# A change to a kernel

A Trainium2 kernel in Tile. Each change is traced through the code before it is run; then its result is given, and at the end why.

## The inputs

From the reference program:

~~~python
D_MODEL = 1024
BATCH = 1
SEQ = 512
DEPTH = 1
D_CONV = 512
CONV_GROUPS = 8
CONV_WIDTH = 3
HG_HEADS = 4
HG_KD = 128
HG_VD = 128
D_HG = HG_HEADS * HG_KD
D_MIX = D_CONV + D_HG
D_IN = 3 * D_CONV + 4 * D_HG
CHUNK = 32
PEER_HEADS = 8
N_KEYS = 128
N_EXPERTS = N_KEYS * N_KEYS
D_QUERY = 256
HALF_Q = D_QUERY // 2
PEER_TOPK = 16
TOKEN_BLOCK = 128
EPS = 1e-6
kernel_name = "hymba_conv_hgrn2_peer_block"
_drawn_inputs = setup_inputs
def setup_inputs(seed: int = 0) -> dict:
    key = jax.random.key(seed)
    ks = jax.random.split(key, 16)
    f32 = jnp.float32
    nrm = lambda k, shp: jax.random.normal(k, shp, f32)
    return {
        "x": nrm(ks[0], (BATCH, SEQ, D_MODEL)),
        "norm_mix": 1.0 + 0.02 * nrm(ks[1], (DEPTH, D_MODEL)),
        "w_in": nrm(ks[2], (DEPTH, D_MODEL, D_IN)) * D_MODEL ** -0.5,
        "conv_w": nrm(ks[3], (DEPTH, CONV_WIDTH, D_CONV)) * CONV_WIDTH ** -0.5,
        "conv_gain": 1.0 + 0.02 * nrm(ks[4], (DEPTH, D_CONV)),
        "hg_lb_logits": 0.1 * nrm(ks[5], (DEPTH + 1, D_HG)),
        "hg_gain": 1.0 + 0.02 * nrm(ks[6], (DEPTH, HG_VD)),
        "w_out": nrm(ks[7], (DEPTH, D_MIX, D_MODEL)) * D_MIX ** -0.5,
        "norm_ffn": 1.0 + 0.02 * nrm(ks[8], (DEPTH, D_MODEL)),
        "peer_wq": nrm(ks[9], (DEPTH, D_MODEL, PEER_HEADS * D_QUERY)) * D_MODEL ** -0.5,
        "peer_keys": nrm(ks[10], (DEPTH, PEER_HEADS, 2, N_KEYS, HALF_Q)) * HALF_Q ** -0.5,
        "peer_u": nrm(ks[11], (DEPTH, N_EXPERTS, D_MODEL)) * D_MODEL ** -0.5,
        "peer_v": nrm(ks[12], (DEPTH, N_EXPERTS, D_MODEL)) * PEER_HEADS ** -0.5,
        "norm_f": 1.0 + 0.02 * nrm(ks[13], (D_MODEL,)),
    }
def setup_inputs(seed=0):
    import zlib
    import numpy as np
    out = dict(_drawn_inputs(seed))
    spreads = {}
    factors = {'conv_gain': 8.456,
     'hg_lb_logits': 5.408,
     'hg_gain': 12.493,
     'norm_ffn': 8.644,
     'norm_f': 7.547}
    for name, (base, spread) in spreads.items():
        noise = np.random.default_rng([zlib.crc32(name.encode()), seed]).standard_normal(out[name].shape)
        drawn = base * np.exp(spread * noise) if base else spread * noise
        out[name] = __import__('jax').numpy.asarray(drawn.astype(out[name].dtype))
    for name, factor in factors.items():
        out[name] = (out[name] * factor).astype(out[name].dtype)
    return out
~~~

## The kernel

This version passes the check below.

~~~python
from contextlib import ExitStack
import numpy as np
import concourse.bacc as bacc
import concourse.bass as bass
import concourse.tile as tile
from concourse import mybir
from concourse.bass_utils import run_bass_kernel_spmd
F32 = mybir.dt.float32
F32R = mybir.dt.float32r
F16 = mybir.dt.float16
I32 = mybir.dt.int32
U32 = mybir.dt.uint32
AF = mybir.ActivationFunctionType
OP = mybir.AluOpType
AX = mybir.AxisListType
PSUM = bass.MemoryType.PSUM
DRAM = bass.MemoryType.DRAM
P = 128
T = 512
D = 1024
ND = D // P
NB = T // P
H = 8
NHP = 2 * H
K = 16
NK = 128
HG = 4
CH = 32
TD = T - P
EPS = 1e-6
QS = 128.0 ** -0.5
GSC = 2.0 ** 14
LOWEST = -3.4028234e38
SPILL = 64
LAG = 3
TAIL = 4
EARLY = 40
PACE = (2.2, 1.0)
E0POS = 0
OFFU = 16
OFFV = 16
GQ = 'scalar'
LQ = 'scalar'
STARTS = (16, 24, 29, 33, 36, 38, 40)
STEPS = (16, 8, 5, 4, 3, 2, 2)
NCAND = 50
OORD = (0, 2, 3, 1)
PRM = dict(norm_mix=0, conv_w=8, conv_gain=20, lb=24, hg_gain=32)
NPRM = 33
def body(ctx, tc, a):
    nc = tc.nc
    V, S, G, PE = nc.vector, nc.scalar, nc.gpsimd, nc.tensor
    def sb(name, bufs=1, **kw):
        return ctx.enter_context(tc.tile_pool(name=name, bufs=bufs, **kw))
    cst = sb("cst")
    hp = sb("hp")
    ws = sb("ws", 4)
    sm = sb("sm", 2)
    dr = sb("dr", space=DRAM)
    psA = sb("psA", 2, space=PSUM)
    def const(name, shape, dt=F32):
        return cst.tile(shape, dt, name=name)
    prm = const("prm", [P, NPRM])
    ident = const("ident", [P, P])
    maskc = const("maskc", [P, P], I32)
    gmask = const("gmask", [P, 2])
    scanm = const("scanm", [P, T])
    ones = const("ones", [P, 2])
    def gain(nm, j):
        return prm[:, PRM[nm] + j:PRM[nm] + j + 1]
    def rstd_of(ms, scale, n, tag="r"):
        v = sm.tile([P, n], F32, tag=tag + "a", name="va")
        V.tensor_scalar(v, ms, scale, EPS, op0=OP.mult, op1=OP.add)
        s = sm.tile([P, n], F32, tag=tag + "s", name="vs")
        S.activation(s, v, AF.Sqrt)
        r = sm.tile([P, n], F32, tag=tag + "r", name="vr")
        V.reciprocal(r, s)
        q = sm.tile([P, n], F32, tag=tag + "q", name="vq")
        V.tensor_mul(q, v, r)
        V.scalar_tensor_tensor(q, r, -0.5, q, op0=OP.mult, op1=OP.mult)
        o = sm.tile([P, n], F32, tag=tag + "o", name="vo")
        V.scalar_tensor_tensor(o, q, 1.5, r, op0=OP.add, op1=OP.mult)
        return o
    def split(src):
        hi = ws.tile([P, D], F32R, tag="hi", name="whi")
        S.activation(hi, src, AF.Copy)
        lo = ws.tile([P, D], F32R, tag="lo", name="wlo")
        V.tensor_sub(lo, src, hi.bitcast(F32))
        return hi, lo
    def wunit(src):
        raw = ring[0]()
        nc.sync.dma_start(out=raw, in_=src)
        return split(raw)
    ring = [None]
    def raw_ring(pool, bufs):
        ring[0] = lambda: pool.tile([P, D], F32, tag="raw", name="wraw", bufs=bufs)
    def mm3(out, l, r, first, last):
        PE.matmul(out, l[0], r[0], start=first, stop=False)
        PE.matmul(out, l[0], r[1], start=False, stop=False)
        PE.matmul(out, l[1], r[0], start=False, stop=last)
    hT = (hp.tile([P, ND, T], F32R, tag="hi", name="hThi"), hp.tile([P, ND, T], F32R, tag="lo", name="hTlo"))
    x1d = dr.tile([NB, P, D], F32, name="x1d")
    h2d = dr.tile([P, D], F32, name="h2d")
    Gd = dr.tile([NK // 4, P, TD // CH, 4, CH], F32, name="Gd")
    Ad = dr.tile([SPILL, P, TD], F32, name="Ad")
    mp = sb("mp", 2)
    front = ExitStack()
    psM = front.enter_context(tc.tile_pool(name="psM", bufs=6, space=PSUM))
    raw_ring(front.enter_context(tc.tile_pool(name="rf", bufs=1)), 4)
    fp = front.enter_context(tc.tile_pool(name="fp", bufs=1))
    ft = front.enter_context(tc.tile_pool(name="ft", bufs=7))
    def ps():
        return psM.tile([P, T], F32, tag="m", name="pm")
    def tmp(n=T):
        return ft.tile([P, T + 4], F32, tag="t", name="tmp")[:, :n]
    def big(tag, shape, dt=F32):
        return fp.tile(shape, dt, tag=tag, name=tag)
    xT = [big(t, [P, 2, T]) for t in ("F", "K", "G", "E1")]
    for t, nm in ((prm, "prm"), (ident, "ident")):
        S.dma_start(out=t, in_=a[nm])
    wraw = []
    for i in range(4):
        nc.sync.dma_start(out=xT[i], in_=a["xt"][:, 2 * i:2 * i + 2, :])
        wraw.append(ring[0]())
        nc.sync.dma_start(out=wraw[i], in_=a["w_in"][16 + i])
    G.memset(ones, 1.0)
    def make_h(dc):
        t = xT[dc // 2][:, dc % 2, :]
        S.activation(hT[0][:, dc, :], t, AF.Copy, scale=gain("norm_mix", dc))
        V.scalar_tensor_tensor(hT[1][:, dc, :], t, gain("norm_mix", dc), hT[0][:, dc, :].bitcast(F32), op0=OP.mult,
                               op1=OP.subtract)
    def proj_mm(o, w, dc):
        sl = slice(dc * P, (dc + 1) * P)
        mm3(o, (w[0][:, sl], w[1][:, sl]), (hT[0][:, dc, :], hT[1][:, dc, :]), dc == 0, dc == ND - 1)
    def proj(unit):
        w = wunit(a["w_in"][unit])
        o = ps()
        for dc in range(ND):
            proj_mm(o, w, dc)
        return o
    wf = []
    for i in range(4):
        make_h(2 * i)
        make_h(2 * i + 1)
        wf.append(split(wraw[i]))
    for t, nm in ((scanm, "scanm"), (maskc, "maskc"), (gmask, "gmask")):
        S.dma_start(out=t, in_=a[nm])
    pf = [ps() for h in range(HG)]
    for r in range(7):
        for h in range(HG):
            dd = r - h
            if 0 <= dd < 4:
                for dc in (2 * dd, 2 * dd + 1):
                    proj_mm(pf[h], wf[h], dc)
    acc = big("E2", [P, 2, T])
    sq = big("Q", [P, 2, T])
    for i in range(4):
        S.activation(sq if i else acc, xT[i], AF.Square)
        if i:
            V.tensor_add(acc, acc, sq)
    V.tensor_add(acc[:, 0, :], acc[:, 0, :], acc[:, 1, :])
    pm = psA.tile([P, T], F32, tag="a", name="pms")
    for tb in range(NB):
        PE.matmul(pm[:, 2 * tb:2 * tb + 2], acc[:, 0, tb * P:(tb + 1) * P], ones, start=True, stop=True)
    rs = rstd_of(pm[:, 0:2 * NB], 1.0 / D, 2 * NB)
    pr = psA.tile([P, T], F32, tag="a", name="prs")
    for tb in range(NB):
        PE.matmul(pr[:, tb * P:(tb + 1) * P], rs[:, 2 * tb:2 * tb + 1].to_broadcast([P, P]), ident, start=True, stop=True)
    rb = big("rb", [P, T])
    S.activation(rb, pr, AF.Copy)
    rb2 = big("rb2", [P, T])
    V.tensor_mul(rb2, rb, rb)
    lbe = sm.tile([P, HG], F32, name="lbe", bufs=1)
    l0, l1 = prm[:, PRM["lb"]:PRM["lb"] + HG], prm[:, PRM["lb"] + HG:PRM["lb"] + 2 * HG]
    lmx = sm.tile([P, HG], F32, name="lmx", bufs=1)
    V.tensor_max(lmx, l0, l1)
    e0 = sm.tile([P, HG], F32, name="e0", bufs=1)
    e1 = sm.tile([P, HG], F32, name="e1", bufs=1)
    V.tensor_sub(e0, l0, lmx)
    V.tensor_sub(e1, l1, lmx)
    S.activation(e0, e0, AF.Exp)
    S.activation(e1, e1, AF.Exp)
    V.tensor_add(e1, e0, e1)
    V.reciprocal(e1, e1)
    V.tensor_mul(lbe, e0, e1)
    lom = sm.tile([P, HG], F32, name="lom", bufs=1)
    V.tensor_scalar(lom, lbe, -1.0, 1.0, op0=OP.mult, op1=OP.add)
    tF, tQ = big("F", [P, HG, T]), big("Q", [P, HG, T])
    for h in range(HG):
        V.tensor_mul(tF[:, h, :], pf[h], rb)
        S.activation(tF[:, h, :], tF[:, h, :], AF.Sigmoid)
        V.tensor_scalar(tF[:, h, :], tF[:, h, :], lom[:, h:h + 1], lbe[:, h:h + 1], op0=OP.mult, op1=OP.add)
    for h in range(HG):
        o = proj(12 + h)
        t = tmp()
        V.tensor_mul(tQ[:, h, :], o, rb)
        S.activation(t, tQ[:, h, :], AF.Sigmoid)
        V.scalar_tensor_tensor(tQ[:, h, :], tQ[:, h, :], QS, t, op0=OP.mult, op1=OP.mult)
    v = big("v", [P, NB, HG * P])
    vw = [wunit(a["w_v"][i]) for i in range(3)]
    pv = [ps() for _ in range(NB)]
    for i in range(4):
        w = vw[i] if i < 3 else wunit(a["w_v"][i])
        for tb in range(NB):
            for k in range(2):
                dc = 2 * i + k
                mm3(pv[tb], (hT[0][:, dc, tb * P:(tb + 1) * P], hT[1][:, dc, tb * P:(tb + 1) * P]),
                    (w[0][:, k * T:(k + 1) * T], w[1][:, k * T:(k + 1) * T]), dc == 0, dc == ND - 1)
    for tb in range(NB):
        S.activation(v[:, tb, :], pv[tb], AF.Copy, scale=rs[:, 2 * tb:2 * tb + 1])
    gs = big("gs", [P, HG, T])
    for h in range(HG):
        o = proj(24 + h)
        t = tmp()
        V.tensor_mul(gs[:, h, :], o, rb)
        S.activation(t, gs[:, h, :], AF.Sigmoid)
        V.scalar_tensor_tensor(gs[:, h, :], gs[:, h, :], gain("hg_gain", 0), t, op0=OP.mult, op1=OP.mult)
    tK, tG = big("K", [P, HG, T]), big("G", [P, HG, T])
    tE1, tE2 = big("E1", [P, HG, T]), big("E2", [P, HG, T])
    dec = sm.tile([P, HG, NB * 4], F32, name="dec", bufs=1)
    for h in range(HG):
        V.tensor_scalar(tK[:, h, :], tF[:, h, :], -1.0, 1.0, op0=OP.mult, op1=OP.add)
        S.activation(tF[:, h, :], tF[:, h, :], AF.Ln)
        V.tensor_tensor_scan(tG[:, h, :], scanm, tF[:, h, :], 0.0, op0=OP.mult, op1=OP.add)
    for h in range(HG):
        g3 = tG[:, h, :].rearrange("p (n c) -> p n c", c=CH)
        S.activation(tE1[:, h, :], tG[:, h, :], AF.Exp)
        S.activation(tE2[:, h, :], tG[:, h, :], AF.Exp, scale=-1.0)
        V.tensor_sub(tF[:, h, :].rearrange("p (n c) -> p n c", c=CH),
                     g3[:, :, CH - 1:CH].to_broadcast([P, T // CH, CH]), g3)
        S.activation(tF[:, h, :], tF[:, h, :], AF.Exp)
        V.tensor_copy(dec[:, h, :], tE1[:, h, :].rearrange("p (n c) -> p n c", c=CH)[:, :, CH - 1])
        V.tensor_mul(tQ[:, h, :], tQ[:, h, :], tE1[:, h, :])
        V.tensor_mul(tE2[:, h, :], tE2[:, h, :], tK[:, h, :])
        V.tensor_mul(tF[:, h, :], tF[:, h, :], tK[:, h, :])
    keT = big("K", [P, NB, HG * P])
    At = big("G", [P, NB, HG, P])
    G.memset(At, 0.0)
    mixT = (big("mhi", [P, ND, T], F32R), big("mlo", [P, ND, T], F32R))
    Sst = [tmp().rearrange("p (h c) -> p h c", h=HG)]
    G.memset(Sst[0], 0.0)
    osn = big("E1", [P, NB, HG, P])
    def hgrn_pre(tb):
        o = ps()
        for h in range(HG):
            PE.transpose(o[:, h * P:(h + 1) * P], tF[:, h, tb * P:(tb + 1) * P], ident)
        S.activation(keT[:, tb, :], o, AF.Copy)
        o = ps()
        for h in range(HG):
            PE.matmul(o[:, h * P:(h + 1) * P], tE2[:, h, tb * P:(tb + 1) * P], tQ[:, h, tb * P:(tb + 1) * P],
                      start=True, stop=True)
        V.copy_predicated(At[:, tb, :, :], maskc[:, None, :].to_broadcast([P, HG, P]),
                          o.rearrange("p (h c) -> p h c", h=HG))
    def hgrn_state(tb):
        st = []
        new = big(("F", "E2")[tb % 2], [P, 4, HG, P])
        for j in range(4):
            n = 4 * tb + j
            st.append(Sst[0])
            if n == 4 * NB - 1:
                break
            u = ps()
            r = slice(j * CH, (j + 1) * CH)
            for h in range(HG):
                PE.matmul(u[:, h * P:(h + 1) * P], keT[r, tb, h * P:(h + 1) * P], v[r, tb, h * P:(h + 1) * P],
                          start=True, stop=True)
            s = new[:, j, :, :]
            if n == 0:
                S.activation(s.rearrange("p h c -> p (h c)"), u, AF.Copy)
            else:
                for h in range(HG):
                    V.scalar_tensor_tensor(s[:, h, :], Sst[0][:, h, :], dec[:, h, n:n + 1], u[:, h * P:(h + 1) * P],
                                           op0=OP.mult, op1=OP.add)
            Sst[0] = s
        return st
    def hgrn_out(tb, st):
        ms = sm.tile([P, HG], F32, tag="oms", name="oms")
        os_ = []
        for h in range(HG):
            o = psA.tile([P, T], F32, tag="a", name="po")[:, :P]
            PE.matmul(o, At[:, tb, h, :], v[:, tb, h * P:(h + 1) * P], start=True, stop=False)
            for j in range(4):
                PE.matmul(o[j * CH:(j + 1) * CH, :], tQ[:, h, tb * P + j * CH:tb * P + (j + 1) * CH],
                          st[j][:, h, :], start=False, stop=True, tile_position=(0, j * CH))
            os_.append(osn[:, tb, h, :])
            S.activation(os_[h], o, AF.Copy)
            S.activation(tmp(P), os_[h], AF.Square, accum_out=ms[:, h:h + 1])
        r = rstd_of(ms, 1.0 / P, HG, "o")
        for h in range(HG):
            V.tensor_scalar(os_[h], os_[h], r[:, h:h + 1], None, op0=OP.mult)
        return os_
    def hgrn_mix(tb, os_):
        pt = ps()
        for h in range(HG):
            PE.transpose(pt[:, h * P:(h + 1) * P], os_[h], ident)
        cs = slice(tb * P, (tb + 1) * P)
        t = tmp()
        t3 = t.rearrange("p (h c) -> p h c", h=HG)
        V.tensor_mul(t3, pt.rearrange("p (h c) -> p h c", h=HG), gs[:, :, cs])
        S.activation(mixT[0][:, 4:8, cs], t3, AF.Copy)
        V.tensor_sub(mixT[1][:, 4:8, cs], t3, mixT[0][:, 4:8, cs].bitcast(F32))
    def conv_c(fc):
        pc = proj(fc)
        c = tmp()
        V.tensor_mul(c, pc, rb2)
        return c
    def conv_h(fc, c):
        ph = proj(4 + fc)
        u = tmp(T + 4)
        G.memset(u[:, 0:4], 0.0)
        V.tensor_mul(u[:, 4:], c, ph)
        y = tmp()
        cw = [gain("conv_w", 4 * j + fc) for j in range(3)]
        V.tensor_scalar(y, u[:, 2:T + 2], cw[0], None, op0=OP.mult)
        V.scalar_tensor_tensor(y, u[:, 3:T + 3], cw[1], y, op0=OP.mult, op1=OP.add)
        V.scalar_tensor_tensor(y, u[:, 4:T + 4], cw[2], y, op0=OP.mult, op1=OP.add)
        V.tensor_mul(y, y, rb)
        return y
    def conv_b(fc, y):
        pb = proj(8 + fc)
        yb = tmp()
        V.tensor_mul(yb, pb, y)
        sq = tmp()
        S.activation(sq, yb, AF.Square)
        return yb, sq
    def conv_norm(yb, sq):
        pm = psA.tile([P, T], F32, tag="a", name="pc")
        for tb in range(NB):
            PE.matmul(pm[:, 2 * tb:2 * tb + 2], sq[:, tb * P:(tb + 1) * P], gmask, start=True, stop=True)
        r = rstd_of(pm[:, :2 * NB], 1.0 / 64, 2 * NB, "c")
        rx = tmp()
        S.activation(rx.rearrange("p (g c) -> p g c", c=64), r.unsqueeze(2).to_broadcast([P, 2 * NB, 64]), AF.Copy)
        return yb, rx
    def conv_mix(fc, yb, rx):
        pr = psA.tile([P, T], F32, tag="a", name="pc")
        for tb in range(NB):
            PE.matmul(pr[:, tb * P:(tb + 1) * P], rx[:, tb * P:(tb + 1) * P], ident, start=True, stop=True)
        t = tmp()
        V.scalar_tensor_tensor(t, yb, gain("conv_gain", fc), pr, op0=OP.mult, op1=OP.mult)
        S.activation(mixT[0][:, fc, :], t, AF.Copy)
        V.tensor_sub(mixT[1][:, fc, :], t, mixT[0][:, fc, :].bitcast(F32))
    late = None
    c = conv_c(0)
    for tb in range(NB):
        hgrn_pre(tb)
    for tb in range(NB):
        st = hgrn_state(tb)
        if late:
            late = (tb - 1,) + conv_norm(*late)
        y = conv_h(tb, c)
        os_ = hgrn_out(tb, st)
        if late:
            conv_mix(*late)
        late = conv_b(tb, y)
        if tb < NB - 1:
            c = conv_c(tb + 1)
            hgrn_mix(tb, os_)
    nfb = fp.tile([P, D], F32, tag="v", name="nfb")
    nc.sync.dma_start(out=nfb, in_=a["norm_ffn"].to_broadcast([P, D]))
    x1 = [big(t, [P, 2, D]) for t in ("F", "K")]
    for tb in range(NB):
        S.dma_start(out=x1[tb // 2][:, tb % 2, :], in_=a["x"][tb * P:(tb + 1) * P, :])
    po = [ps() for _ in range(NB)]
    def out_mm(w, i, tb):
        for k in range(2):
            dc = 2 * i + k
            mm3(po[tb], (mixT[0][:, dc, tb * P:(tb + 1) * P], mixT[1][:, dc, tb * P:(tb + 1) * P]),
                (w[0][:, k * T:(k + 1) * T], w[1][:, k * T:(k + 1) * T]), i == 0 and k == 0, i == OORD[-1] and k == 1)
    def res(tb, hf):
        return x1[tb // 2][:, tb % 2, hf * T:(hf + 1) * T]
    wo = {i: wunit(a["w_out"][0, i]) for i in OORD}
    for tb in range(NB):
        out_mm(wo[0], 0, tb)
    late = (NB - 1,) + conv_norm(*late)
    for tb in range(NB - 1):
        out_mm(wo[2], 2, tb)
    hgrn_mix(NB - 1, os_)
    conv_mix(*late)
    for i, tbs in ((3, (0, 1, 2, 3)), (2, (3,)), (1, (0, 1, 2, 3))):
        for tb in tbs:
            out_mm(wo[i], i, tb)
    ms = sm.tile([P, 2, NB], F32, tag="ms2", name="ms2")
    for tb in range(NB):
        V.tensor_add(res(tb, 0), res(tb, 0), po[tb])
        S.activation(tmp(), res(tb, 0), AF.Square, accum_out=ms[:, 0, tb:tb + 1])
    po = [ps() for _ in range(NB)]
    wo = {i: wunit(a["w_out"][1, i]) for i in OORD}
    def uchunk(c):
        w = wunit(a["u_l"][c])
        o = psA.tile([P, T], F32, tag="a", name="pa")[:, :TD]
        for dc in range(ND):
            sl = slice(dc * P, (dc + 1) * P)
            mm3(o, (w[0][:, sl], w[1][:, sl]), (h2T[0][:, dc, P:], h2T[1][:, dc, P:]), dc == 0, dc == ND - 1)
        gl = mp.tile([P, TD], F32, tag="gl", name="gl", bufs=LAG + 1)
        S.activation(gl, o, AF.Gelu)
        if c < SPILL:
            G.dma_start(out=Ad[c], in_=gl)
        return gl
    h2T = (hp.tile([P, ND, T], F32R, tag="hi", name="h2Thi"), hp.tile([P, ND, T], F32R, tag="lo", name="h2Tlo"))
    h2s = [fp.tile([P, D], F32, tag=t, name="h2s") for t in ("gs", "Q", "G", "E1")]
    def ffn_norm(tb):
        V.tensor_add(res(tb, 1), res(tb, 1), po[tb])
        S.activation(tmp(), res(tb, 1), AF.Square, accum_out=ms[:, 1, tb:tb + 1])
        m = sm.tile([P, 1], F32, tag="m1", name="m1")
        V.tensor_add(m, ms[:, 0, tb:tb + 1], ms[:, 1, tb:tb + 1])
        r = rstd_of(m, 1.0 / D, 1)
        nc.sync.dma_start(out=x1d[tb], in_=x1[tb // 2][:, tb % 2, :])
        for hf in range(2):
            V.scalar_tensor_tensor(h2s[tb][:, hf * T:(hf + 1) * T], res(tb, hf), r, nfb[:, hf * T:(hf + 1) * T],
                                   op0=OP.mult, op1=OP.mult)
    def ffn_t(tb):
        for hf in range(2):
            pt = ps()
            for j in range(4):
                PE.transpose(pt[:, j * P:(j + 1) * P], h2s[tb][:, (4 * hf + j) * P:(4 * hf + j + 1) * P], ident)
            d3 = (slice(None), slice(4 * hf, 4 * hf + 4), slice(tb * P, (tb + 1) * P))
            p3 = pt.rearrange("p (j c) -> p j c", j=4)
            S.activation(h2T[0][d3], p3, AF.Copy)
            V.tensor_sub(h2T[1][d3], p3, h2T[0][d3].bitcast(F32))
    seq = (1, 2, 3, 0)
    for n, tb in enumerate(seq):
        for i in OORD:
            out_mm(wo[i], i, tb)
        ffn_norm(tb)
        if n >= 2:
            ffn_t(seq[n - 2])
    ffn_t(seq[2])
    nc.sync.dma_start(out=h2d, in_=h2s[0])
    uchunk(0)
    ffn_t(seq[3])
    wq0 = [wunit(a["wq"][i]) for i in range(2)]
    front.close()
    kp = sb("kp")
    e_i32 = kp.tile([P, H * K], I32, name="e_i32")
    gate0 = kp.tile([P, H * K], F32, name="gate0")
    act0 = kp.tile([P, H * K], F32, name="act0")
    w0 = kp.tile([P, H * K], F32, name="w0")
    h2n = kp.tile([P, D], F32, name="h2n")
    y0 = kp.tile([P, D], F32, name="y0")
    S.dma_start(out=h2n, in_=h2d)
    G.memset(y0, 0.0)
    sel = ExitStack()
    psS = sel.enter_context(tc.tile_pool(name="psS", bufs=6, space=PSUM))
    raw_ring(sel.enter_context(tc.tile_pool(name="rs", bufs=1)), 8)
    sp = sel.enter_context(tc.tile_pool(name="sp", bufs=1))
    s2 = sel.enter_context(tc.tile_pool(name="s2", bufs=2))
    def ps():
        return psS.tile([P, T], F32, tag="m", name="pm")
    keys = sp.tile([P, NHP, NK], F32, name="keys")
    S.dma_start(out=keys, in_=a["keys"])
    iota4 = sp.tile([P, NK, 4], F16, name="iota4")
    S.dma_start(out=iota4, in_=a["iota4"])
    iota16 = sp.tile([P, K], F16, name="iota16")
    S.dma_start(out=iota16, in_=a["iota16"])
    topv = [sp.tile([P, H, 2, K], F32, name="tv%d" % tb) for tb in range(NB)]
    topi = [sp.tile([P, H, 2, K], U32, name="ti%d" % tb) for tb in range(NB)]
    def top16(src, n, vout, iout):
        V.max(vout[:, 0:8], src)
        V.max_index(iout[:, 0:8], vout[:, 0:8], src)
        r = s2.tile([P, n], F32, tag="mr%d" % n, name="mr")
        V.match_replace(r, vout[:, 0:8], src, LOWEST)
        V.max(vout[:, 8:16], r)
        V.max_index(iout[:, 8:16], vout[:, 8:16], r)
    def query(i):
        w = wq0[i] if i < 2 else wunit(a["wq"][i])
        o = ps()
        for dc in range(ND):
            sl = slice(dc * P, (dc + 1) * P)
            mm3(o, (w[0][:, sl], w[1][:, sl]), (h2T[0][:, dc, :], h2T[1][:, dc, :]), dc == 0, dc == ND - 1)
        q = s2.tile([P, T], F32, tag="A", name="q")
        S.activation(q, o, AF.Copy)
        return q
    def scores(i, q):
        o = ps()
        for tb in range(NB):
            PE.matmul(o[:, tb * NK:(tb + 1) * NK], q[:, tb * P:(tb + 1) * P], keys[:, i, :], start=True, stop=True)
        s = s2.tile([P, NB, NK], F32, tag="B1", name="s")
        S.activation(s.rearrange("p a b -> p (a b)"), o, AF.Copy)
        for tb in (1, 2, 3, 0):
            top16(s[:, tb, :], NK, topv[tb][:, i // 2, i % 2, :], topi[tb][:, i // 2, i % 2, :])
    def pick(tbs):
        n = len(tbs) * H
        cf = sp.tile([P, len(tbs), H, K], F16, tag="cf", name="cf")
        gs = []
        for j, tb in enumerate(tbs):
            v1, v2 = topv[tb][:, :, 0, :], topv[tb][:, :, 1, :]
            cand = s2.tile([P, H, NCAND], F32, tag="B2", name="cand")
            for a0, st, m in ((0, 0, 16), (1, 16, 8), (2, 24, 5), (3, 29, 4), (4, 33, 3)):
                V.tensor_add(cand[:, :, st:st + m], v2[:, :, 0:m], v1[:, :, a0:a0 + 1].to_broadcast([P, H, m]))
            V.tensor_add(cand[:, :, 36:42].rearrange("p h (x y) -> p h x y", y=2),
                         v1[:, :, 5:8].unsqueeze(3).to_broadcast([P, H, 3, 2]),
                         v2[:, :, 0:2].unsqueeze(2).to_broadcast([P, H, 3, 2]))
            V.tensor_add(cand[:, :, 42:50], v1[:, :, 8:16], v2[:, :, 0:1].to_broadcast([P, H, 8]))
            cv = s2.tile([P, H, K], F32, tag="cv", name="cv")
            ci = s2.tile([P, H, K], U32, tag="ci", name="ci")
            for h in range(H):
                top16(cand[:, h, :], NCAND, cv[:, h, :], ci[:, h, :])
            g = sp.tile([P, H, K], F32, tag="g%d" % j, name="g")
            V.tensor_sub(g, cv, cv[:, :, 0:1].to_broadcast([P, H, K]))
            S.activation(g, g, AF.Exp)
            gsum = sp.tile([P, H], F32, tag="gsum", name="gsum")
            V.tensor_reduce(gsum, g, axis=AX.X, op=OP.add)
            V.reciprocal(gsum, gsum)
            V.tensor_mul(g, g, gsum.unsqueeze(2).to_broadcast([P, H, K]))
            gs.append(g.rearrange("p h k -> p (h k)"))
            V.tensor_copy(cf[:, j, :, :], ci)
        cf = cf.rearrange("p j h k -> p (j h k)")
        pa = sp.tile([P, n * K], F16, tag="pa", name="pa")
        pb = sp.tile([P, n * K], F16, tag="pb", name="pb")
        for j, (st, stp) in enumerate(zip(STARTS, STEPS)):
            m2 = s2.tile([P, n * K], F16, tag="B1", name="m2")
            if j:
                m = s2.tile([P, n * K], F16, tag="A", name="m")
                V.tensor_scalar(m, cf, float(st), None, op0=OP.is_ge)
                V.tensor_add(pa, pa, m)
            else:
                V.tensor_scalar(pa, cf, float(st), None, op0=OP.is_ge)
            V.tensor_scalar(m2, cf, float(st), float(stp), op0=OP.is_ge, op1=OP.mult)
            V.tensor_sub(pb, pb if j else cf, m2)
        V.scalar_tensor_tensor(pa, cf, -34.0, pa, op0=OP.add, op1=OP.max)
        V.scalar_tensor_tensor(pb, cf, 42.0, pb, op0=OP.is_lt, op1=OP.mult)
        return pa, pb, gs
    def lookup(tb, j, picked):
        pa, pb, gs = picked
        idx = []
        for p_, pos in ((0, pa), (1, pb)):
            pos = pos[:, j * H * K:(j + 1) * H * K]
            ti = s2.tile([P, H, K], F16, tag="tif", name="tif")
            V.tensor_copy(ti, topi[tb][:, :, p_, :])
            oh = sp.tile([P, H * K, K], F16, tag="oh", name="oh")
            V.tensor_tensor(oh, pos.unsqueeze(2).to_broadcast([P, H * K, K]),
                            iota16[:, None, :].to_broadcast([P, H * K, K]), OP.is_equal)
            oh4 = oh.rearrange("p (h k) j -> p h k j", h=H)
            V.tensor_mul(oh4, oh4, ti.unsqueeze(2).to_broadcast([P, H, K, K]))
            V.tensor_add(oh[:, :, 0:8], oh[:, :, 0:8], oh[:, :, 8:16])
            V.tensor_add(oh[:, :, 0:4], oh[:, :, 0:4], oh[:, :, 4:8])
            V.tensor_add(oh[:, :, 0:2], oh[:, :, 0:2], oh[:, :, 2:4])
            ix = sp.tile([P, H * K], F32, tag="ix%d" % p_, name="ix")
            V.tensor_add(ix, oh[:, :, 0], oh[:, :, 1])
            idx.append(ix)
        return idx[0], idx[1], gs[j]
    def experts0():
        i1, i2, g = lookup(0, 0, pick((0,)))
        V.scalar_tensor_tensor(e_i32, i1, float(NK), i2, op0=OP.mult, op1=OP.add)
        V.tensor_copy(gate0, g)
    gt = {}
    picked = []
    def pick_dense():
        picked.append(pick((1, 2, 3)))
    def gate_t(tb):
        i1, i2, g = lookup(tb, tb - 1, picked[0])
        o = ps()
        for j, t in enumerate((i1, i2, g)):
            PE.transpose(o[:, j * P:(j + 1) * P], t, ident)
        r = s2.tile([P, 4, P], F16, tag="gt", name="gt")
        S.activation(r[:, 0:2, :].rearrange("p a b -> p (a b)"), o[:, 0:2 * P], AF.Copy)
        S.activation(r[:, 2, :], o[:, 2 * P:3 * P], AF.Copy, scale=GSC)
        V.scalar_tensor_tensor(r[:, 3, :], o[:, 2 * P:3 * P], GSC, r[:, 2, :], op0=OP.mult, op1=OP.subtract)
        gt[tb] = r
    stg = {}
    def gate_m(tb, b):
        r = gt[tb]
        def view(j):
            return r[:, j, b * 16:(b + 1) * 16].rearrange("p (q t) -> p q t", t=4).unsqueeze(2).to_broadcast(
                [P, 4, NK, 4])
        io = iota4[:, None, :, :].to_broadcast([P, 4, NK, 4])
        A = s2.tile([P, 4, NK, 4], F16, tag="A", name="A")
        B1 = s2.tile([P, 4, NK, 4], F16, tag="B1", name="B1")
        B2 = s2.tile([P, 4, NK, 4], F16, tag="B2", name="B2")
        V.tensor_tensor(A, io, view(0), OP.is_equal)
        V.tensor_tensor(B1, io, view(1), OP.is_equal)
        V.tensor_mul(B2, B1, view(3))
        V.tensor_mul(B1, B1, view(2))
        if b % 2 == 0:
            stg[0] = s2.tile([P, NK // 4, 4, CH], F32, tag="stg", name="stg")
        st = stg[0].rearrange("p g c t -> p t (g c)")
        for q in range(4):
            o = ps()
            o3 = o.rearrange("p (t i) -> p t i", t=4)
            for t in range(4):
                PE.matmul(o3[:, t, :], A[:, q, :, t], B2[:, q, :, t], start=True, stop=False)
                PE.matmul(o3[:, t, :], A[:, q, :, t], B1[:, q, :, t], start=False, stop=True)
            t0 = (b % 2) * 16 + q * 4
            S.activation(st[:, t0:t0 + 4, :], o3, AF.Copy, scale=1.0 / GSC)
        if b % 2 == 1:
            blk = (tb - 1) * 4 + b // 2
            G.dma_start(out=Gd[:, :, blk].rearrange("g p c t -> p g (c t)"),
                        in_=stg[0].rearrange("p g c t -> p g (c t)"))
    prev = None
    for i in range(NHP):
        q = query(i)
        if i:
            scores(i - 1, prev)
        prev = q
    scores(NHP - 1, prev)
    def rows(tab, j):
        t = ring[0]()
        G.indirect_dma_start(out=t, out_offset=None, in_=a[tab],
                             in_offset=bass.IndirectOffsetOnAxis(ap=e_i32[:, j:j + 1], axis=0))
        return t
    def gu(j):
        r = rows("u", j)
        if j % 16 < OFFU:
            V.tensor_mul(r, r, h2n)
            S.activation(r, r, AF.Copy, accum_out=act0[:, j:j + 1])
        else:
            V.scalar_tensor_tensor(r, r, 1.0, h2n, op0=OP.mult, op1=OP.mult, accum_out=act0[:, j:j + 1])
        if j % 16 == 15:
            s = slice(j - 15, j + 1)
            S.activation(w0[:, s], act0[:, s], AF.Gelu)
            V.tensor_mul(w0[:, s], w0[:, s], gate0[:, s])
    def gv(j):
        r = rows("v", j)
        if j % 16 < OFFV:
            S.activation(r, r, AF.Copy, scale=w0[:, j:j + 1])
            V.tensor_add(y0, y0, r)
        else:
            V.scalar_tensor_tensor(y0, r, w0[:, j:j + 1], y0, op0=OP.mult, op1=OP.add)
    slots = [(gu, j) for j in range(16)]
    for b in range(1, 8):
        for j in range(16):
            slots += [(gu, 16 * b + j), (gv, 16 * b - 16 + j)]
    slots += [(gv, 112 + j) for j in range(16)]
    slots = slots[::-1]
    def take(n):
        for _ in range(n):
            if slots:
                f, j = slots.pop()
                f(j)
    work = [(30.0, pick_dense, ())]
    if E0POS == 0:
        work = [(14.0, experts0, ())] + work
    for tb in (1, 2, 3):
        work.append((8.0, gate_t, (tb,)))
        for b in range(8):
            work.append((4.6, gate_m, (tb, b)))
        if E0POS == tb:
            work.append((14.0, experts0, ()))
    total = sum(w[0] for w in work)
    done, nu, ng = 0.0, 1, 0
    for cost, f, args in work:
        f(*args)
        done += cost
        while nu < SPILL and nu < SPILL * done / total:
            uchunk(nu)
            nu += 1
        while f is gate_m and ng < EARLY * done / total:
            take(1)
            ng += 1
    gls = {}
    for k in range(LAG):
        gls[SPILL + k] = uchunk(SPILL + k)
    sel.close()
    psY = sb("psY", 1, space=PSUM)
    raw_ring(sb("rm", 1), 12)
    vp = sb("vp", 2)
    yp = [[psY.tile([P, T], F32, name="y%d%d" % (tb, hf)) for hf in range(2)] for tb in range(3)]
    Gt = {}
    def gload(g):
        Gt[g] = vp.tile([P, TD // CH, 4, CH], F32, tag="G", name="Gt", bufs=3)
        getattr(nc, GQ).dma_start(out=Gt[g].rearrange("p b c t -> p (b c t)"), in_=Gd[g].rearrange("p b c t -> p (b c t)"))
    def vchunk(c, gl):
        if gl is None:
            gl = vp.tile([P, TD], F32, tag="glr", name="glr", bufs=4)
            getattr(nc, LQ).dma_start(out=gl, in_=Ad[c])
        vh, vl = wunit(a["v_l"][c])
        w = vp.tile([P, TD], F32, tag="w", name="w", bufs=4)
        V.tensor_mul(w.rearrange("p (b t) -> p b t", t=CH), gl.rearrange("p (b t) -> p b t", t=CH),
                     Gt[c // 4][:, :, c % 4, :])
        wh = vp.tile([P, TD], F32R, tag="wh", name="wh", bufs=4)
        S.activation(wh, w, AF.Copy)
        wl = vp.tile([P, TD], F32R, tag="wl", name="wl", bufs=4)
        V.tensor_sub(wl, w, wh.bitcast(F32))
        return wh, wl, vh, vl
    def vmm(ops, tb, first, last):
        wh, wl, vh, vl = ops
        ts_ = slice(tb * P, (tb + 1) * P)
        for hf in range(2):
            cs = slice(hf * T, (hf + 1) * T)
            mm3(yp[tb][hf], (wh[:, ts_], wl[:, ts_]), (vh[:, cs], vl[:, cs]), first, last)
    order = list(range(SPILL, NK)) + list(range(SPILL))
    gload(order[0] // 4)
    gload(order[0] // 4 + 1)
    acc_ = 0.0
    tail = []
    for n, c in enumerate(order):
        if n % 4 == 0 and n // 4 + 2 < NK // 4:
            gload(order[n + 8] // 4)
        if SPILL + n + LAG < NK:
            gls[SPILL + n + LAG] = uchunk(SPILL + n + LAG)
            acc_ += PACE[0]
        else:
            acc_ += PACE[1]
        ops = vchunk(c, gls.pop(c, None))
        if n < NK - TAIL:
            for tb in range(3):
                vmm(ops, tb, n == 0, False)
        else:
            tail.append(ops)
        k = int(acc_)
        acc_ -= k
        take(k)
    take(len(slots))
    nfb = vp.tile([P, D], F32, name="nfb", bufs=1)
    S.dma_start(out=nfb, in_=a["norm_f"].to_broadcast([P, D]))
    def finish(tb, ys):
        xx = vp.tile([P, D], F32, tag="xx", name="xx")
        S.dma_start(out=xx, in_=x1d[tb])
        ms = sm.tile([P, 2], F32, tag="fms", name="fms")
        jk = vp.tile([P, D], F32, tag="jk", name="jk", bufs=2)
        for hf in range(2):
            cs = slice(hf * T, (hf + 1) * T)
            V.tensor_add(xx[:, cs], xx[:, cs], ys[hf])
            S.activation(jk[:, cs], xx[:, cs], AF.Square, accum_out=ms[:, hf:hf + 1])
        m = sm.tile([P, 1], F32, tag="m1", name="m1")
        V.tensor_add(m, ms[:, 0:1], ms[:, 1:2])
        r = rstd_of(m, 1.0 / D, 1, "f")
        for hf in range(2):
            cs = slice(hf * T, (hf + 1) * T)
            V.scalar_tensor_tensor(xx[:, cs], xx[:, cs], r[:, 0:1], nfb[:, cs], op0=OP.mult, op1=OP.mult)
            nc.sync.dma_start(out=a["out"][tb * P:(tb + 1) * P, cs], in_=xx[:, cs])
    finish(0, [y0[:, 0:T], y0[:, T:]])
    for tb in range(3):
        for n, ops in enumerate(tail):
            vmm(ops, tb, False, n == TAIL - 1)
        finish(tb + 1, yp[tb])
def kernel(x, norm_mix, w_in, conv_w, conv_gain, hg_lb_logits, hg_gain, w_out, norm_ffn, peer_wq, peer_keys,
           peer_u, peer_v, norm_f):
    c = np.ascontiguousarray
    x, norm_mix, w_in, conv_w, conv_gain, hg_lb_logits, hg_gain, w_out, norm_ffn, peer_wq, peer_keys, peer_u, \
        peer_v, norm_f = (np.asarray(t) for t in (
            x, norm_mix, w_in, conv_w, conv_gain, hg_lb_logits, hg_gain, w_out, norm_ffn, peer_wq, peer_keys,
            peer_u, peer_v, norm_f))
    w = w_in[0]
    def cols(m, n):
        return c(m.reshape(ND, P, n, P).transpose(2, 1, 0, 3).reshape(n, P, D))
    def wide(m):
        return c(m.reshape(4, 2, P, T).transpose(0, 2, 1, 3).reshape(4, P, D))
    pos = np.arange(P)
    prm = np.concatenate([norm_mix[0].reshape(8, P), conv_w[0].reshape(12, P), conv_gain[0].reshape(4, P),
                          hg_lb_logits.reshape(8, P), hg_gain[0].reshape(1, P)], axis=0).T
    ins = dict(
        x=c(x[0]),
        xt=c(x[0].T.reshape(ND, P, T).transpose(1, 0, 2)),
        prm=c(prm),
        w_in=cols(w, 28),
        w_v=wide(w[:, 2560:3072]),
        w_out=c(np.stack([wide(w_out[0][:, :T]), wide(w_out[0][:, T:])])),
        wq=cols(peer_wq[0], 16),
        keys=c(peer_keys[0].reshape(NHP, NK, P).transpose(2, 0, 1)),
        u=c(peer_u[0]),
        v=c(peer_v[0]),
        u_l=c(peer_u[0].reshape(NK, NK, ND, P).transpose(1, 3, 2, 0).reshape(NK, P, D)),
        v_l=c(peer_v[0].reshape(NK, NK, D).transpose(1, 0, 2)),
        norm_ffn=c(norm_ffn[0].reshape(1, D)),
        norm_f=c(norm_f.reshape(1, D)),
        ident=np.eye(P, dtype=np.float32),
        maskc=c(((pos[:, None] <= pos[None, :]) & (pos[:, None] // CH == pos[None, :] // CH)).astype(np.int32)),
        gmask=c((pos[:, None] // 64 == np.arange(2)[None, :]).astype(np.float32)),
        scanm=c(np.broadcast_to((np.arange(T) % CH != 0).astype(np.float32), (P, T))),
        iota4=c(np.broadcast_to(pos[None, :, None], (P, P, 4)).astype(np.float16)),
        iota16=c(np.broadcast_to(np.arange(K)[None, :], (P, K)).astype(np.float16)),
    )
    nc = bacc.Bacc("TRN2", target_bir_lowering=False, num_devices=1)
    a = {n: nc.dram_tensor("in_%s_dram" % n, t.shape, mybir.dt.from_np(t.dtype), kind="ExternalInput").ap()
         for n, t in ins.items()}
    a["out"] = nc.dram_tensor("out_0_dram", (T, D), F32, kind="ExternalOutput").ap()
    with tile.TileContext(nc, schedule_with_timeline_sim=True) as tc, ExitStack() as ctx:
        body(ctx, tc, a)
    r = run_bass_kernel_spmd(nc, [{"in_%s_dram" % n: t for n, t in ins.items()}], core_ids=[0])
    return r.results[0]["out_0_dram"].reshape(1, T, D)
~~~

## The check

Each version is built for the chip and then run in the instruction-level simulator with its race detector on. The run must end, and the outputs must be finite and agree with the reference within bounds. A version can fail by a data race, a semaphore race, a deadlock, NaN or inf, wrong values, a read of memory that it has not written, or a refusal by the build. The simulator fills memory that was never written with NaN and refuses most reads of bytes that still belong to an earlier tile. Tile gives a tile its slot at its first write; tiles of one tag take their slots in the order in which the code first writes them, while other ready work may be reordered; a deadlock over slots is found when the kernel is built.

## Change 1, to the kernel above

~~~diff
--- before.py
+++ after.py
@@ -31,15 +31,15 @@
 QS = 128.0 ** -0.5
 GSC = 2.0 ** 14
 LOWEST = -3.4028234e38
-SPILL = 64
+SPILL = 72
 LAG = 3
 TAIL = 4
-EARLY = 40
-PACE = (2.2, 1.0)
-E0POS = 0
-OFFU = 16
-OFFV = 16
-GQ = 'scalar'
+EARLY = 30
+PACE = (2.65, 1.1)
+E0POS = 3
+OFFU = 0
+OFFV = 0
+GQ = 'gpsimd'
 LQ = 'scalar'
 STARTS = (16, 24, 29, 33, 36, 38, 40)
 STEPS = (16, 8, 5, 4, 3, 2, 2)
@@ -644,7 +644,7 @@
         while nu < SPILL and nu < SPILL * done / total:
             uchunk(nu)
             nu += 1
-        while f is gate_m and ng < EARLY * done / total:
+        while f is gate_m and args[0] > E0POS and ng < EARLY * done / total:
             take(1)
             ng += 1
     gls = {}
~~~

### Trace

1. The diff, in order.
- `SPILL` 64→72: the shape of `Ad`, the spill test in `uchunk`, the chunk `order`, the `gls` keys, the `gload` groups.
- `EARLY` 40→30 and `PACE` (2.65, 1.1): how many `gu`/`gv` slots `take` emits, and where.
- `E0POS` 0→3: `experts0` moves behind the last `gate_m(3, 7)`; tags `cf`, `pa`, `pb`, `g0`, `ix0`, `ix1`, `oh`, `tif`, `A`, `B1`, `B2`.
- `OFFU`, `OFFV` 16→0: the `else` arms of `gu` and `gv`, touching `act0`, `w0`, `y0` and the tag `raw`.
- `GQ` to `gpsimd`: the queue that fills `Gt` (tag `G`, 3 slots) from `Gd`.
- The guard `args[0] > E0POS` on the early `take`.

2. Do all 72 spilled chunks get written? `total = sum(w[0] for w in work)` and `done += cost` add the same numbers in the same order: 30, then three times (8 + 8·4.6), then 14, about 178.4. After `pick_dense`, 72·30/178.4 is 12.1, so `uchunk` 1 to 12 run. A middle trip, after `gate_m(1, 7)`, has done = 74.8 and bound 30.2, so `nu` ends at 31. At the end the bound is 72 within one rounding, and even a value just under 72 lets `nu` = 71 through. `uchunk(0)` ran earlier. `Ad[0..71]` are all written by `if c < SPILL`, and `Ad` has 72 rows.

3. Does every `gls.pop(c, None)` find its tile? Before the loop, keys 72, 73, 74 are made. At n = 0, 72+0+3 = 75 is made and 72 popped. At n = 52, key 127 is made and 124 popped. At n = 53 the test 128 < 128 fails; 125, 126 and 127 are popped at n = 53, 54, 55. At n = 56, c = 0 gives None and `Ad[0]` is loaded. Tag `gl` has 4 slots: at n = 0, keys 72 to 75 fill them; key 76 at n = 1 waits for the product that read 72, which is earlier in the code. No chunk of 72 or above is sought in `Ad`.

4. Are the `Gt` groups aligned with the new order? 72/4 = 18. The first loads are groups 18 and 19; n = 0 loads `order[8] // 4` = 80/4 = 20. n = 4 loads 21, which takes the slot of 18, last read at n = 3. n = 48 loads `order[56] // 4` = 0, used from n = 56. n = 116 loads `order[124] // 4` = 68/4 = 17, used at n = 124 to 127. At n = 120, 30+2 < 32 is false. All 32 groups are loaded once, each before its use.

5. Does moving the `Gt` load to the GpSimd queue lose an order against the writer, `G.dma_start(out=Gd[:, :, blk]...)`? The Trainium skill's DMA page says two DMAs on one queue are not ordered for a read of what the first wrote; only the full completion count is. So issue order cannot serve. `Gd` is a tile of pool `dr`, so its write and its read are recorded as a dependency, and the wait is produced on the DMA's own semaphore rather than on the engine's program order. The operands are DRAM to SBUF, same dtype, 1536 contiguous floats per partition, legal from GpSimd. This closes.

6. Can that queue form a circle? In one trip the GpSimd queue carries `gload`, then the row gathers of `take`. A `gload` waits for the V product of the group three before. That product needs `gl` (an earlier `uchunk` or the scalar queue's load). The gathers wait for `raw` slots among 12, whose earlier holders are the weights of `wunit`, freed by `split`, and earlier rows, freed by the V operations. Neither waits for a later gather or a later `gload`. In the middle trip n = 20, `gload(order[28] // 4)` = 25 needs group 22's slot (n = 16 to 19), already behind. No circle.

7. With `experts0` last, do single-slot tags of `sp` hurt? `picked[0]` holds `pa`, `pb` and `g0`, `g1`, `g2` from `pick((1, 2, 3))`. The last reads are in `gate_t(3)`: `lookup(3, 2, picked[0])`. `work` appends `experts0` after `gate_m(3, 7)`, hence after those reads. `pick((0,))` then takes `cf`, `pa`, `pb`, `g0` with [P, 128] shapes in slots sized for 384 columns. `ix0` and `ix1` of `gate_t(3)` were read by its transposes. `topv[0]` and `topi[0]` have their own tags and stay. Had the insertion come at tb = 1, `pa` would have been overwritten under a live reader; here it is not.

8. Does any `take` precede `experts0`? `args[0] > 3` is false for tb = 1, 2, 3, so no early slot runs. `e_i32` and `gate0` are in `kp`, written before `sel.close()` in program order, and first read by `gu(0)` at n = 0. For non-`gate_m` work, `f is gate_m` cuts off before `args[0]`, so the empty tuple of `experts0` is not indexed.

9. Are all 256 slots emitted? 53 trips at 2.65 give 140.45; 75 at 1.1 give 82.5; about 222 are taken in the loop. `take(len(slots))` emits the remaining 34 or so. Each `gv(16b-16+j)` follows `gu(16b-1)`, which fills the whole 16-column `w0` slice. `finish(0, ...)` comes after the drain.

10. Is the `gu` else arm sound? `V.scalar_tensor_tensor(r, r, 1.0, h2n, ..., accum_out=act0[:, j:j + 1])` reads two SBUF fp32 tensors from partition 0 with an immediate scalar; output equals input exactly, at the same step. The accumulated value should be the row sum of r·h2n, equal to the ACT version up to fp32 rounding. `act0` is never cleared; this matters only if the output added to old contents. The Trainium skill describes an accumulator output as an extra accumulator read written to its destination, a write. That the reduction is a sum for this form is not stated; it is the remaining unknown.

11. The `gv` else arm: `y0 = r*w0[j] + y0`, with a [P, 1] fp32 scalar and `y0` cleared by `G.memset`. `w0` is produced on V by `tensor_mul` and now read on V. The skill warns that a same-engine scalar read without a semaphore is stale; both are tracked tiles, so the wait is generated. The 128 updates of `y0` form a tracked chain.

12. Space: `Ad` grows in DRAM only, to 72·128·384·4 = 14,155,776 bytes. No SBUF pool gains a buffer or a larger shape. PSUM remains 2 + 6 banks.

13. Weighing: indices, ring orders and live ranges all close. The riskiest new access is the accumulator write to `act0` by the fused product; it closes on its being a plain output read only by the following Gelu. Next is the `Gd` read on its writer's queue, closed by the tracked DRAM tile. The forecast is a pass.

Verdict before the run: it passes the check (chance of passing: 88 in 100).

### Result

The version passed the check.

## Why change 1 passed

A near version read memory that it had not written, or went out of bounds:

~~~text
RuntimeError: Attempt to read data for sbuf tensor e_i32_2208 (id: 311) accessed memory that's potentially conflicting with
  - wraw_2141 (line 96, 
~~~

From that version to this one:

~~~diff
--- before.py
+++ after.py
@@ -645,5 +645,5 @@
             uchunk(nu)
             nu += 1
-        while f is gate_m and ng < EARLY * done / total:
+        while f is gate_m and args[0] > E0POS and ng < EARLY * done / total:
             take(1)
             ng += 1
~~~

The version holds because no expert slot runs before its indices exist. With `E0POS = 3`, `experts0`, the only writer of `e_i32` and `gate0`, is appended after `gate_m(3, 7)`. `gu` gathers rows through `e_i32[:, j:j + 1]`, and the early `take(1)` sits in the `gate_m` items before it. The guard `args[0] > E0POS` is false for tb = 1, 2 and 3, so no slot is taken there. The first `gu(0)` comes from the main loop.

Without that guard, the first `gate_m(1, 0)` meets `ng < EARLY * done / total`, that is 0 < 30·42.6/178.4, and emits `gu(0)`. Its gather then precedes every write of `e_i32` in the code. Tile orders a read behind the tile's earlier writes, and here it has none of `e_i32` to wait for. The message names exactly this read: `e_i32` over bytes that conflict with `wraw`, a weight tile of a raw ring; likely the ring of `front`, closed before `kp` opens. The one differing line is the guard.

The rule, from the code and the message, is that a tile's write must precede its read in the code. On a chip the near version would gather by leftover bytes (not run). In the kernel before the change, `E0POS == 0` put `experts0` first in `work`, which protected the same `take`. The simulator pass itself settles nothing about the chip.

The trace in hindsight. The forecast was right. Step 8 decided it: it found that the guard is false for tb = 1, 2, 3, and that `e_i32` and `gate0` are written before the first `gu(0)`. Its weighing in step 13 ranked the accumulator write and the `Gd` read as riskier, and did not name this guard. Three side remarks are false, and none bears on the verdict. Step 7 says that with the insertion at tb = 1 `pa` would have been overwritten under a live reader; Tile holds a slot until its last reader is done, so the second `pa` would wait for reads that come later in the code, and those reads are in the first writes of later `oh` tiles, which must follow the first write of the `oh` in `experts0` that reads the second `pa`: here that is a deadlock over slots at the build, not an overwrite. Step 7 also counts `g0` among the slots sized for 384 columns, but its tag holds 128 columns in both calls of `pick`. Step 8 says that `gate0` is first read by `gu(0)`; `gu` reads it only where `j % 16 == 15`, so first in `gu(15)`. The recounts agree: total 178.4, bound 30.19 at done = 74.8, 222.95 slots paced with 222 taken and 34 left, and 14,155,776 bytes in `Ad`. The pass settles, for the simulator, step 10's open doubt that `accum_out` of `scalar_tensor_tensor` gives the row sum without a cleared `act0`. Step 10 rested on that assumption.

To carry over. When a producer is moved later in a list of interleaved work, find every consumer that a pacing loop can emit between the old and new positions, and check that a guard holds it back until the producer's write has been emitted.
